# A change to a kernel

A Trainium2 kernel in Tile. Each change is traced through the code before it is run; then its result is given, and at the end why.

## The inputs

From the reference program:

~~~python
D_MODEL = 1024
BATCH = 1
SEQ = 2048
DEPTH = 1
GRID_W = 64
CTX_LEN = 256
D_S5 = D_MODEL // 2
D_CONF = D_MODEL - D_S5
D_MIX = D_S5 + D_CONF
S5_GROUP = 16
S5_GROUPS = D_S5 // S5_GROUP
S5_STATE = 64
CONV_K = 31
FFN_K = 3
D_FF = 2816
N_MOD = 6
EPS = 1e-6
LN_EPS = 1e-5
DT_MIN = 1e-3
DT_MAX = 1e-1
C_STD = 0.5
kernel_name = "hymba_style_s5_conformer_dit_block"
_drawn_inputs = setup_inputs
def setup_inputs(seed: int = 0) -> dict:
    key = jax.random.key(seed)
    ks = jax.random.split(key, 32)
    nrm = jax.random.normal
    G, P = S5_GROUPS, S5_STATE
    lam_im0 = math.pi * jnp.arange(P, dtype=jnp.float32)
    return {
        "x": nrm(ks[0], (BATCH, SEQ, D_MODEL), jnp.float32),
        "c": nrm(ks[1], (BATCH, D_MODEL), jnp.float32),
        "ctx": nrm(ks[2], (BATCH, CTX_LEN, D_MODEL), jnp.float32),
        "c_ctx": nrm(ks[3], (D_MODEL,), jnp.float32),
        "norm1_g": 1.0 + 0.05 * nrm(ks[4], (DEPTH, D_MODEL)),
        "norm2_g": 1.0 + 0.05 * nrm(ks[5], (DEPTH, D_MODEL)),
        "w_mod": 0.5 * D_MODEL ** -0.5 * nrm(ks[6], (DEPTH, D_MODEL, N_MOD * D_MODEL)),
        "b_mod": 0.02 * nrm(ks[7], (DEPTH, N_MOD * D_MODEL)),
        "w_in": D_MODEL ** -0.5 * nrm(ks[8], (DEPTH, D_MODEL, D_S5 + 2 * D_CONF)),
        "s5_lam_re": -0.5 + 0.01 * nrm(ks[9], (DEPTH, 2, G, P)),
        "s5_lam_im": lam_im0 + 0.01 * nrm(ks[10], (DEPTH, 2, G, P)),
        "s5_log_dt": jax.random.uniform(ks[11], (DEPTH, 2, G), minval=math.log(DT_MIN), maxval=math.log(DT_MAX)),
        "s5_b_re": (2 * S5_GROUP) ** -0.5 * nrm(ks[12], (DEPTH, 2, G, P, S5_GROUP)),
        "s5_b_im": (2 * S5_GROUP) ** -0.5 * nrm(ks[13], (DEPTH, 2, G, P, S5_GROUP)),
        "s5_c_re": C_STD * nrm(ks[14], (DEPTH, 2, G, S5_GROUP, P)),
        "s5_c_im": C_STD * nrm(ks[15], (DEPTH, 2, G, S5_GROUP, P)),
        "s5_d": nrm(ks[16], (DEPTH, D_S5)),
        "w_glu": D_S5 ** -0.5 * nrm(ks[17], (DEPTH, D_S5, D_S5)),
        "b_glu": 0.02 * nrm(ks[18], (DEPTH, D_S5)),
        "conf_w": CONV_K ** -0.5 * nrm(ks[19], (DEPTH, CONV_K, D_CONF)),
        "conf_b": 0.02 * nrm(ks[20], (DEPTH, D_CONF)),
        "conf_ln_g": 1.0 + 0.05 * nrm(ks[21], (DEPTH, D_CONF)),
        "conf_ln_b": 0.02 * nrm(ks[22], (DEPTH, D_CONF)),
        "w_out": D_MIX ** -0.5 * nrm(ks[23], (DEPTH, D_MIX, D_MODEL)),
        "ffn_w_up": D_MODEL ** -0.5 * nrm(ks[24], (DEPTH, D_MODEL, 2 * D_FF)),
        "ffn_conv_w": FFN_K ** -0.5 * nrm(ks[25], (DEPTH, FFN_K, D_FF)),
        "ffn_conv_b": 0.02 * nrm(ks[26], (DEPTH, D_FF)),
        "ffn_w_down": D_FF ** -0.5 * nrm(ks[27], (DEPTH, D_FF, D_MODEL)),
        "final_g": 1.0 + 0.05 * nrm(ks[28], (D_MODEL,)),
    }
def setup_inputs(seed=0):
    import zlib
    import numpy as np
    out = dict(_drawn_inputs(seed))
    spreads = {}
    factors = {'ctx': 7.474,
     'c_ctx': 8.0,
     'norm1_g': 6.747,
     'norm2_g': 3.493,
     'b_mod': 2.806,
     's5_lam_re': 8.0,
     'b_glu': 8.0,
     'conf_b': 8.0,
     'conf_ln_g': 7.629,
     'conf_ln_b': 8.0,
     'ffn_conv_b': 8.0}
    for name, (base, spread) in spreads.items():
        noise = np.random.default_rng([zlib.crc32(name.encode()), seed]).standard_normal(out[name].shape)
        drawn = base * np.exp(spread * noise) if base else spread * noise
        out[name] = __import__('jax').numpy.asarray(drawn.astype(out[name].dtype))
    for name, factor in factors.items():
        out[name] = (out[name] * factor).astype(out[name].dtype)
    return out
~~~

## The kernel

This version passes the check below. Parts that the changes do not touch are left out, as marked.

~~~python
from contextlib import ExitStack
import numpy as np
import concourse.bass as bass
import concourse.tile as tile
from concourse import mybir
from concourse._compat import with_exitstack
FT = mybir.dt.float32
FR = mybir.dt.float32r
I32 = mybir.dt.int32
AF = mybir.ActivationFunctionType
OP = mybir.AluOpType
PSUM = bass.MemoryType.PSUM
DRAM = bass.MemoryType.DRAM
D = 1024
KT = 8
NQ = 4
TQ = 512
NG = 32
# ... lines 19 to 21 left out
NL = 128
NC_ = 16
NK = NL + NC_
NKX = NK + NC_
NF = 22
W = 64
CK = 31
# ... lines 29 to 37 stand in the diff
COLS = {}
_o = 0
for _n, _w in (("c2", 16), ("bmod", 48), ("n1", 8), ("n2", 8), ("fg", 8), ("bglu", 4), ("cw", 4 * CK),
               ("cb", 4), ("lg", 4), ("lb", 4), ("fw", NF * 3), ("fb", NF)):
    COLS[_n] = (_o, _w)
    _o += _w
NCOL = _o
@with_exitstack
def tile_block(ctx, tc, xl, cxl, wmod, cols, s5p, dcol, eye, win, wglu, wout, wup, wdn, out):
    nc = tc.nc
# ... lines 48 to 61 stand in the diff
        return pp_["ax"].tile([128, 512], FT, name="ax")
    def ps_fl():
        return pp_["fl"].tile([128, 512], FT, name="fl")
    U_d = dr.tile([NG, 16, 16, NK], FT, name="U_d")
    KC_d = dr.tile([NB, 128, 496], FT, name="KC_d")
    WI_d = dr.tile([2, NB, 128, GB * 256], FT, name="WI_d")
# ... lines 68 to 75 stand in the diff
    SY.dma_start(cl, cols)
    def col(n, i=None):
        o, w = COLS[n]
        return cl[:, o:o + w] if i is None else cl[:, o + i:o + i + 1]
    ident = const.tile([128, 128], FT, name="ident")
# ... lines 81 to 83 left out
    on1k = const.tile([128, 128], FT, name="on1k")
    V.memset(on1k, 1.0 / 1024)
    on512 = const.tile([128, 128], FT, name="on512")
    V.memset(on512, 1.0 / 512)
# ... lines 88 to 112 stand in the diff
    scw = const.tile([128, KT, 32], FT, name="scw")
    V.memset(scw, 0.0)
    A.activation(sc2, col("c2"), AF.Silu)
    V.tensor_copy(scw[:, :, 0:2], sc2.rearrange("p (k v) -> p k v", v=2))
    def mod_block(n, pool, fill=False):
        ps = ps_fl() if fill else ps_ax()
# ... lines 119 to 125 stand in the diff
                j = kt % 4
                TE.matmul(ps[32 * j:32 * j + 32, :], lhsT=scw[:, kt, :], rhs=wr[:, k2, :], start=(kt < 4),
                          stop=(kt >= 4), tile_position=(0, 32 * j), skip_group_check=True)
        mr = pool.tile([128, 512], FT, name="mr", bufs=1)
        A.copy(mr, ps)
        pt = ps_fl() if fill else ps_ax()
        for b in range(4):
            TE.transpose(pt[:, b * 128:b * 128 + 128], mr[:, b * 128:b * 128 + 128], ident)
        src = pt.rearrange("p (b j r) -> p b r j", b=4, j=4)[:, :, 0:2, :]
        m = mod[:, 4 * n:4 * n + 4, :]
        V.tensor_reduce(m, src, axis=mybir.AxisListType.X, op=OP.add)
        V.tensor_tensor(m, m, col("bmod")[:, 4 * n:4 * n + 4].unsqueeze(2).to_broadcast([128, 4, 2]), op=OP.add)
    def scale_rows(i, g, blk, v):
        V.scalar_tensor_tensor(gs[:, i, :], mod[:, blk:blk + 8, v], 1.0, col(g), op0=OP.add, op1=OP.mult)
    def split_w(wr, n=1024, tag="w", bufs=None, eng=None):
        h = wp.tile([128, 1024], FR, name=tag + "H", bufs=bufs)
        l = wp.tile([128, 1024], FR, name=tag + "L", bufs=bufs)
# ... lines 143 to 145 left out
    def load_w(src, tag="w", bufs=None, eng=None):
        wr = wp.tile([128, 1024], FT, name="wr", bufs=4)
        SY.dma_start(wr, src)
        return split_w(wr, 1024, tag, bufs, eng)
    def mm3(ps, wh, wl, xh, xlo, first, last):
        TE.matmul(ps, lhsT=wh, rhs=xh, start=first, stop=False)
        TE.matmul(ps, lhsT=wh, rhs=xlo, start=False, stop=False)
        TE.matmul(ps, lhsT=wl, rhs=xh, start=False, stop=last)
    rt = ExitStack()
    cg = rt.enter_context(tc.tile_pool(name="cg", bufs=2, side="right", reuse_waits="tile"))
    tw = ExitStack()
    tbw = tw.enter_context(tc.tile_pool(name="tbw", bufs=1, side="right", reuse_waits="tile"))
    p1 = ExitStack()
    xr_p = p1.enter_context(tc.tile_pool(name="xr_p", bufs=8, reuse_waits="tile"))
    sm = p1.enter_context(tc.tile_pool(name="sm", bufs=2, reuse_waits="tile"))
    tb = p1.enter_context(tc.tile_pool(name="tb", bufs=1, reuse_waits="tile"))
    def xload(q):
        n, nk = (256, 4) if q is None else (512, 2)
        src = cxl if q is None else xl[q]
        r = []
        for h in range(KT // nk):
            t = xr_p.tile([128, nk, n], FT, name="xr")
# ... lines 168 to 172 left out
        acc = sm.tile([128, nk, n], FT, name="acc", bufs=1)
        A.activation(acc, xs[0], AF.Square)
        for t in xs[1:]:
            sq = sm.tile([128, nk, n], FT, name="sq", bufs=1)
            A.activation(sq, t, AF.Square)
            V.tensor_tensor(acc, acc, sq, op=OP.add)
        ms = ps_ax()
# ... lines 180 to 182 left out
    def xapply(xs, n, rb, gi, shb, v, spill=None):
        nk = KT // len(xs)
        H = xp.tile([128, KT, 512], FR, name="xH")
        L = xp.tile([128, KT, 512], FR, name="xL")
        for i, t in enumerate(xs):
            for k in range(nk):
                kt = i * nk + k
                sh = mod[:, shb + kt, v:v + 1]
# ... lines 191 to 198 left out
            if spill is not None:
                ks = slice(i * nk, (i + 1) * nk)
                A.copy(H[:, ks, :], t)
                V.tensor_tensor(L[:, ks, :], t, H[:, ks, :].bitcast(FT), op=OP.subtract)
                SY.dma_start(X_d[spill, :, ks, :], t)
# ... lines 204 to 227 stand in the diff
    SY.dma_start(sp, s5p[:, :192])
    xc = xload(None)
    for n in (2, 3):
        mod_block(n, sm)
# ... lines 232 to 249 left out
    def ts(o, i, s1, s2, o0, o1=None):
# ... lines 251 to 256 left out
        V.tensor_tensor(o, a, b, op=op)
        return o
    def stt(o, a, s, b, o0, o1):
        V.scalar_tensor_tensor(o, a, s, b, op0=o0, op1=o1)
# ... lines 261 to 280 left out
    n_, r_ = tiny(), tiny()
# ... lines 282 to 289 left out
    A.activation(sh_, r_, AF.Sin, scale=0.5)
# ... lines 291 to 320 left out
        tv = tmp.rearrange("p g c -> p (g c)")[:, :n * 64].rearrange("p (n g) -> p n g", n=n)
# ... lines 322 to 333 left out
    BA = tbw.tile([128, 66, 16], FT, name="BA")
# ... lines 335 to 340 left out
    tt(BA[:, 0:64, :], b1, bc16(qr), OP.mult)
    tt(tmp, b2, bc16(t1), OP.mult)
    tt(BA[:, 0:64, :], BA[:, 0:64, :], tmp, OP.add)
    tt(BB, b2, bc16(t2), OP.mult)
# ... lines 345 to 361 stand in the diff
    tv_ = ExitStack()
    tbv = tv_.enter_context(tc.tile_pool(name="tbv", bufs=1, side="right", reuse_waits="tile"))
    tu_ = ExitStack()
    tbu = tu_.enter_context(tc.tile_pool(name="tbu", bufs=1, side="right", reuse_waits="tile"))
    def win_tab(d, gb, engs):
        g0 = d * 32 + gb * GB
        wt = tbu.tile([128, 1024], FT, name="wt", bufs=1)
        for i, g2 in enumerate((g0, g0 + 2)):
            eng = engs[i]
# ... lines 371 to 391 left out
        ps = ps_fl()
# ... lines 393 to 423 left out
    def s5_pass(x, q):
        H, L = x
# ... lines 426 to 428 left out
        for j in range(4):
            wh, wl = load_w(win[j], eng=P)
            whv = wh.rearrange("p (k m) -> p k m", k=KT)
            wlv = wl.rearrange("p (k m) -> p k m", k=KT)
            u = tb.tile([128, T, 32], FT, name="ut", bufs=2)
            ps = ps_mm()
            for k in range(KT):
# ... lines 436 to 442 stand in the diff
        av = ac.rearrange("p (r w) -> p r w", w=W)
        gv = gt.rearrange("p (r w) -> p r w", w=W)
# ... lines 445 to 451 stand in the diff
            pt = cf.tile([128, 512], FT, name="pt", bufs=2)
            ln = W - abs(d)
            tv = pt[:, :8 * ln].rearrange("p (r w) -> p r w", w=ln)
            A.activation(tv, gv[:, :, max(0, d):W - max(0, -d)], AF.Copy, scale=cw[:, 15 + d:16 + d])
            o = pv[:, :, max(0, -d):W - max(0, d)]
            P.tensor_tensor(o, o, tv, op=OP.add)
        for d in ds[:30 - NP]:
            yield
            o = av[:, :, max(0, -d):W - max(0, d)]
            i = gv[:, :, max(0, d):W - max(0, -d)]
# ... lines 462 to 482 stand in the diff
                wlv = wl.rearrange("p (k m) -> p k m", k=KT)
                ps = ps_mm()
                for k in range(KT):
                    mm3(ps, whv[:, k], wlv[:, k], H[:, k, :], L[:, k, :], k == 0, k == KT - 1)
                pp.append(ps)
# ... lines 488 to 494 stand in the diff
        for _ in range(n):
            t = next(tabs)
            win_tab(t // 8, t % 8, (V, V))
# ... lines 498 to 503 left out
        X[q] = xapply(*x, rb, 0, 0, 0, q if q > 1 else None)
# ... lines 505 to 520 left out
    s5_pass(X[0], 0)
    s5_pass(X[1], 1)
    tu_.close()
# ... lines 524 to 534 stand in the diff
        wi = []
        for d in range(2):
            w_ = s_in.tile([128, GB, 2, 128], FT, name="wi", bufs=WB)
            SY.dma_start(w_.rearrange("p g k m -> p (g k m)"), WI_d[d, gb])
# ... lines 539 to 541 left out
        for i in range(2):
            a = gb * 2 + i
            for d in range(2):
                ps = ps_ax() if d == 0 else pp_["cv"].tile([128, 512], FT, name="cv")
                for ri in range(2):
                    for k in range(2):
                        for b in range(2):
                            sil = TE.matmul(ps[64 * b:64 * b + 64, ri * NK:(ri + 1) * NK],
                                      lhsT=wi[d][:, 2 * i + b, k, ri * 64:(ri + 1) * 64],
                                      rhs=u[:, k, 2 * i + b, :], start=(k == 0), stop=(k == 1),
# ... lines 552 to 561 stand in the diff
    cf = rt.enter_context(tc.tile_pool(name="cf", bufs=2, side="right", reuse_waits="tile"))
    sap = [list(q) for q in S[:, :, :, :, 0].ap]
    def sview(nf, rep=False, four=False):
        base = S[:, :, :, :, nf]
# ... lines 566 to 626 stand in the diff
            for k in range(2):
                TE.matmul(o, lhsT=u[:, k, 2 * i + g, NC_:NK], rhs=M[:, g, k, :], start=(k == 0),
                          stop=False)
            TE.matmul(o, lhsT=h0[:, g, :], rhs=wf[:, 0, g, 16:272], start=False, stop=False)
# ... lines 631 to 634 left out
        if a % 4 == 3:
            yv = yL[:, j % 2].rearrange("p a b -> p (a b)").rearrange("p (t e) -> p t e", t=T)
            yq = yH[:, j % 2].rearrange("p a b -> p (a b)").rearrange("p (h t k) -> p t h k", h=2, t=T)
            for t4 in range(4):
                pt = ps_ax()
                for t in range(4):
                    TE.transpose(pt[:, t * 128:(t + 1) * 128], yv[:, 4 * t4 + t, :], ident)
                A.activation(yq[:, 4 * t4:4 * t4 + 4], pt.rearrange("p (t h k) -> p t h k", t=4, h=2),
# ... lines 643 to 654 stand in the diff
        wr = wp.tile([128, 1024], FT, name="wr", bufs=4)
        SY.dma_start(wr, wglu[:, 2 * h:2 * h + 2, :].rearrange("p k m -> p (k m)"))
        wv = wr.rearrange("p (k m) -> p k m", k=2)
        A.copy(wgH[:, 2 * h:2 * h + 2, :], wv)
        V.tensor_tensor(wgL[:, 2 * h:2 * h + 2, :], wv, wgH[:, 2 * h:2 * h + 2, :].bitcast(FT), op=OP.subtract)
    yqs = {}
    def load_y(half):
        yq = gp.tile([128, 4, T, 64], FT, name="yq")
# ... lines 663 to 692 stand in the diff
        gL = gp.tile([128, 4, TQ], FR, name="gL")
        for j in range(4):
            h4 = gH[:, j, :].rearrange("p (k t) -> p k t", t=T)
# ... lines 696 to 726 stand in the diff
            for k in range(KT):
                mm3(ps, whv[:, k], wlv[:, k], mH[:, k], mL[:, k], k == 0, k == KT - 1)
            xb = lp.tile([128, TQ], FT, name="xb")
            SY.dma_start(xb, xl[q, :, m, :])
            V.scalar_tensor_tensor(xb, ps, mod[:, 16 + m, 0:1], xb, op0=OP.mult, op1=OP.add)
            SY.dma_start(H_d[q, :, m, :], xb)
# ... lines 733 to 846 stand in the diff
    def cols_of(v):
        return v.reshape(-1, 128).T
    x = f["x"][0].reshape(4, 512, 8, 128).transpose(0, 3, 2, 1)
    cx = f["ctx"][0].reshape(256, 8, 128).transpose(2, 1, 0)
    wmod = f["w_mod"][0].reshape(8, 128, 12, 512).transpose(2, 1, 0, 3)
    c2 = np.stack([f["c"][0], f["c_ctx"]], -1).reshape(8, 128, 2).transpose(1, 0, 2).reshape(128, 16)
    parts = dict(c2=c2, bmod=cols_of(f["b_mod"][0]), n1=cols_of(f["norm1_g"][0]), n2=cols_of(f["norm2_g"][0]),
                 fg=cols_of(f["final_g"]), bglu=cols_of(f["b_glu"][0]),
                 cw=f["conf_w"][0].reshape(31, 4, 128).transpose(2, 1, 0).reshape(128, 124),
                 cb=cols_of(f["conf_b"][0]), lg=cols_of(f["conf_ln_g"][0]), lb=cols_of(f["conf_ln_b"][0]),
                 fw=f["ffn_conv_w"][0].reshape(3, 22, 128).transpose(2, 1, 0).reshape(128, 66),
                 fb=cols_of(f["ffn_conv_b"][0]))
# ... lines 859 to 877 left out
def kernel(**inputs):
# ... lines 879 to 882 left out
    for name, a in _lay(inputs).items():
        a = np.ascontiguousarray(a)
        arrays[f"in_{name}"] = a
        args.append(nc.dram_tensor(f"in_{name}", a.shape, mybir.dt.from_np(a.dtype), kind="ExternalInput").ap())
    args.append(nc.dram_tensor("out_0", (4, 128, 8, 512), FT, kind="ExternalOutput").ap())
# ... lines 888 to 892 left out
~~~

## The check

Each version is built for the chip and then run in the instruction-level simulator with its race detector on. The run must end, and the outputs must be finite and agree with the reference within bounds. A version can fail by a data race, a semaphore race, a deadlock, NaN or inf, wrong values, a read of memory that it has not written, or a refusal by the build. The simulator fills memory that was never written with NaN and refuses most reads of bytes that still belong to an earlier tile. Tile gives a tile its slot at its first write; tiles of one tag take their slots in the order in which the code first writes them, while other ready work may be reordered; a deadlock over slots is found when the kernel is built. The race detector takes semaphore waits and drains, with what follows from them, as order. Queue order serves between TensorE's matmuls and transposes, except in the row-tile case below; on another engine it does not order a compute instruction's write after an earlier compute instruction's read, whatever the distance. It also counts as data races, when nothing orders them, two engines on one PSUM bank and 32-partition quadrant, reads included; two matmuls from different row tiles of one tiling mode into one bank and quadrant; and two Pool instructions in which different Q7 cores both read or both write the same 16 partitions, the cores being counted from each operand's start partition. A wait on an engine's compute instruction covers its earlier compute instructions. Most reads of SBUF or PSUM bytes last written under another tensor's name are refused, padding included.

## Change 1, to the kernel above

~~~diff
--- before.py
+++ after.py
@@ -29,9 +29,19 @@
 EPS = 1e-6
 LN_EPS = 1e-5
 NP = 10
-SC0 = 100
-PRE = 0
 UB = 2
+MB = (0, 1, 1, 1)
+MC = (1, 1, 1, 1)
+MD = (1, 0, 0, 0)
+ECS = "VPPPP"
+CG = 20
+CP = 6
+CS = 12
+KA = 14
+PJ = (0,) + (4,) * 9 + (0,) * 4
+KX = 9
+OP_ = 2
+EA = (None, None)
 WB = 4
 WV = (5, 9, 13)
 TB = (2, 5, 5, 4)
@@ -48,14 +58,16 @@
     V, A, P, TE, SY = nc.vector, nc.scalar, nc.gpsimd, nc.tensor, nc.sync
     const = ctx.enter_context(tc.tile_pool(name="const", bufs=1))
     dr = ctx.enter_context(tc.tile_pool(name="dr", bufs=1, space=DRAM))
-    xp = ctx.enter_context(tc.tile_pool(name="xp", bufs=2))
     wp = ctx.enter_context(tc.tile_pool(name="wp", bufs=2))
+    xps = ExitStack()
+    xp = xps.enter_context(tc.tile_pool(name="xp", bufs=2, reuse_waits="tile"))
     pp_ = {}
     pss = ExitStack()
     def psums(**kw):
         for k, v in kw.items():
             pp_[k] = pss.enter_context(tc.tile_pool(name="ps_" + k, bufs=v, space=PSUM, reuse_waits="tile"))
     psums(mm=3, ax=2, fl=1, cv=2)
+    EC = [{"V": V, "P": P}[e] for e in ECS]
     def ps_mm():
         return pp_["mm"].tile([128, 512], FT, name="mm")
     def ps_ax():
@@ -68,8 +80,7 @@
     WA_d = dr.tile([NB, 2, 128, 2, 2 * 272], FT, name="WA_d")
     Y_d = dr.tile([2, 4, 128, T * 64], FT, name="Y_d")
     G_d = dr.tile([NQ, 4, 128, TQ], FT, name="G_d")
-    W_d = dr.tile([NQ, 128, 4, TQ], FT, name="W_d")
-    V_d = dr.tile([NQ, 128, 4, TQ], FT, name="V_d")
+    M_d = dr.tile([NQ, 128, KT, TQ], FT, name="M_d")
     H_d = dr.tile([NQ, 128, KT, TQ], FT, name="H_d")
     X_d = dr.tile([NQ, 128, KT, TQ], FT, name="X_d")
     cl = const.tile([128, NCOL], FT, name="cl")
@@ -88,25 +99,30 @@
     epsc = const.tile([128, 2], FT, name="epsc")
     V.memset(epsc[:, 0:1], EPS)
     V.memset(epsc[:, 1:2], LN_EPS)
-    def rstd_bc(ms, n, pool, eps):
+    def rstd_col(ms, n, pool, eps, tag="vr", ps=ps_ax, st=None):
         nb = n // 128
-        vr = pool.tile([32, 512], FT, name="vr", bufs=1)
+        vr = pool.tile([128, 512], FT, name=tag, bufs=1)[:32]
         A.activation(vr[:, :n], ms[:32, :n], AF.Identity, bias=epsc[:32, eps:eps + 1])
-        pt = ps_ax()
+        pt = ps()
         for b in range(nb):
             TE.transpose(pt[:, b * 32:b * 32 + 32], vr[:, b * 128:b * 128 + 128], ident[:32, :32])
         v = pt[:, :nb * 32].rearrange("p (b r) -> p b r", r=32)[:, :, 0]
-        st = pool.tile([128, 3, 4], FT, name="stt")
+        if st is None:
+            st = pool.tile([128, 3, 4], FT, name="stt")
         r0, t0, sd = st[:, 0, :nb], st[:, 1, :nb], st[:, 2, :nb]
         A.activation(sd, v, AF.Sqrt)
         V.reciprocal(r0, sd)
         V.scalar_tensor_tensor(t0, r0, -0.5, v, op0=OP.mult, op1=OP.mult)
         V.tensor_tensor(t0, t0, r0, op=OP.mult)
         V.scalar_tensor_tensor(r0, t0, 1.5, r0, op0=OP.add, op1=OP.mult)
-        pb = ps_ax()
-        for b in range(nb):
-            TE.transpose(pb[:, b * 128:b * 128 + 128], st[:, 0, b:b + 1].to_broadcast([128, 128]), ident)
+        return r0
+    def bcast(r0, ps=ps_ax):
+        pb = ps()
+        for b in range(r0.shape[-1]):
+            TE.transpose(pb[:, b * 128:b * 128 + 128], r0[:, b:b + 1].to_broadcast([128, 128]), ident)
         return pb
+    def rstd_bc(ms, n, pool, eps, tag="vr", ps=ps_ax):
+        return bcast(rstd_col(ms, n, pool, eps, tag, ps), ps)
     mod = const.tile([128, 48, 2], FT, name="mod")
     gs = const.tile([128, 3, KT], FT, name="gs")
     sc2 = const.tile([128, 16], FT, name="sc2")
@@ -119,7 +135,10 @@
         if not fill:
             big = xp.tile([128, KT, 512], FT, name="xH" if n % 2 == 0 else "xL")
         for h in range(4):
-            wr = pool.tile([128, 2, 512], FT, name="mw", bufs=2) if fill else big[:, 2 * h:2 * h + 2, :]
+            if fill:
+                wr = wp.tile([128, 1024], FT, name="wr", bufs=4).rearrange("p (k n) -> p k n", k=2)
+            else:
+                wr = big[:, 2 * h:2 * h + 2, :]
             SY.dma_start(wr, wmod[n, :, 2 * h:2 * h + 2, :])
             for k2 in range(2):
                 kt = 2 * h + k2
@@ -204,24 +223,18 @@
         return H, L
     def xhat(xs, n, gi, shb, v, spill=None):
         return xapply(xs, n, xstat(xs, n), gi, shb, v, spill)
-    def xhat_again(q, sh=None, eng=None):
+    def split_load(src, eng, H, L):
+        for h in range(4):
+            xr = wp.tile([128, 1024], FT, name="wr", bufs=4).rearrange("p (k n) -> p k n", k=2)
+            SY.dma_start(xr, src[:, 2 * h:2 * h + 2, :])
+            ks = slice(2 * h, 2 * h + 2)
+            A.copy(H[:, ks, :], xr)
+            (eng or V).tensor_tensor(L[:, ks, :], xr, H[:, ks, :].bitcast(FT), op=OP.subtract)
+        return H, L
+    def xhat_again(q, eng=None):
         H = xp.tile([128, KT, 512], FR, name="xH")
         L = xp.tile([128, KT, 512], FR, name="xL")
-        for h in range(4):
-            xr = wp.tile([128, 2, 512], FT, name="wr", bufs=4)
-            SY.dma_start(xr, X_d[q, :, 2 * h:2 * h + 2, :])
-            if sh is None:
-                ks = slice(2 * h, 2 * h + 2)
-                A.copy(H[:, ks, :], xr)
-                (eng or V).tensor_tensor(L[:, ks, :], xr, H[:, ks, :].bitcast(FT), op=OP.subtract)
-            else:
-                for k in range(2):
-                    kt = 2 * h + k
-                    b = mod[:, sh + kt, 0:1]
-                    A.activation(H[:, kt, :], xr[:, k, :], AF.Identity, bias=b)
-                    V.scalar_tensor_tensor(L[:, kt, :], xr[:, k, :], b, H[:, kt, :].bitcast(FT), op0=OP.add,
-                                           op1=OP.subtract)
-        return H, L
+        return split_load(X_d[q], eng, H, L)
     s5 = ExitStack()
     s5r = s5.enter_context(tc.tile_pool(name="s5r", bufs=1, side="right", reuse_waits="tile"))
     sp = s5r.tile([128, 3 * 64], FT, name="sp")
@@ -345,17 +358,23 @@
     tt(tmp, b1, bc16(qi), OP.mult)
     tt(BB, BB, tmp, OP.subtract)
     ts(c1, c1, sg[:, 1:2], None, OP.mult)
-    CF = const.tile([128, 2, 2, 32], FT, name="CF")
-    cfv = CF.rearrange("p t d (r a) -> p t d r a", r=2)
+    CF = const.tile([128, 3, 2, 2, 32], FT, name="CF")
+    cfv = CF.rearrange("p l t d (a r) -> p l t d a r", r=2)
     for b in range(2):
         rows = slice(64 * b, 64 * b + 64)
         vr_ = LR[rows, 16, :].rearrange("p (d a b) -> p d a b", d=2, b=2)[:, :, :, b]
         vi_ = LI[rows, 16, :].rearrange("p (d a b) -> p d a b", d=2, b=2)[:, :, :, b]
-        V.tensor_copy(cfv[rows, 0, :, 0, :], vr_)
-        V.tensor_copy(cfv[rows, 0, :, 1, :], vr_)
-        V.tensor_copy(cfv[rows, 1, :, 0, :], vi_)
-        V.tensor_scalar(cfv[rows, 1, :, 1, :], vi_, -1.0, None, op0=OP.mult)
-    dg = const.tile([16, NG, 16], FT, name="dg")
+        V.tensor_copy(cfv[rows, 0, 0, :, :, 0], vr_)
+        V.tensor_copy(cfv[rows, 0, 0, :, :, 1], vr_)
+        V.tensor_copy(cfv[rows, 0, 1, :, :, 0], vi_)
+        V.tensor_scalar(cfv[rows, 0, 1, :, :, 1], vi_, -1.0, None, op0=OP.mult)
+    for l in range(2):
+        r_, i_, r2, i2 = CF[:, l, 0], CF[:, l, 1], CF[:, l + 1, 0], CF[:, l + 1, 1]
+        V.tensor_tensor(r2, r_, r_, op=OP.mult)
+        V.tensor_tensor(i2, i_, i_, op=OP.mult)
+        V.tensor_tensor(r2, r2, i2, op=OP.subtract)
+        V.scalar_tensor_tensor(i2, r_, 2.0, i_, op0=OP.mult, op1=OP.mult)
+    dg = tbw.tile([16, NG, 16], FT, name="dg")
     V.tensor_tensor(dg, ident[:16, :16].unsqueeze(1).to_broadcast([16, NG, 16]),
                     dc.unsqueeze(2).to_broadcast([16, NG, 16]), op=OP.mult)
     s5.close()
@@ -436,7 +455,7 @@
                 mm3(ps[:, :n], whv[:, k], wlv[:, k], H[:, k, :n], L[:, k, :n], k == 0, k == KT - 1)
             A.copy(u[:, ::-1, :nk], ps[:, :n].rearrange("p (k s) -> p s k", s=T))
             SY.dma_start(U_d[8 * j:8 * j + 8, :, :, o:o + nk].rearrange("g c s k -> (g c) s k"), u[:, :, :nk])
-    def conv_ops(j, q):
+    def conv_ops(j, q, pa):
         gt = cf.tile([128, 512], FT, name="ci", bufs=2)
         SY.dma_start(gt, G_d[q, j])
         ac = pp_["cv"].tile([128, 512], FT, name="cv")
@@ -445,7 +464,6 @@
         cw = col("cw")[:, j * CK:(j + 1) * CK]
         A.activation(ac, gt, AF.Identity, bias=col("cb", j), scale=cw[:, 15:16])
         ds = [d * sgn for d in range(1, 16) for sgn in (1, -1)]
-        pa = cf.tile([128, 512], FT, name="pa", bufs=2)
         pv = pa.rearrange("p (r w) -> p r w", w=W)
         P.memset(pa, 0.0)
         for d in ds[30 - NP:]:
@@ -462,21 +480,49 @@
             V.scalar_tensor_tensor(o, i, cw[:, 15 + d:16 + d], o, op0=OP.mult, op1=OP.add)
         yield
         V.tensor_tensor(pa, ac, pa, op=OP.add)
-        A.dma_start(V_d[q, :, j, :], pa)
     def conv_all():
         for q in range(NQ):
+            a = cf.tile([128, 4, TQ], FT, name="la", bufs=2)
             for j in range(4):
-                for _ in conv_ops(j, q):
+                for _ in conv_ops(j, q, a[:, j, :]):
                     yield q
+            for _ in layer_norm(q, a):
+                yield q
+    def layer_norm(q, a):
+        def col_mean(f):
+            ts_ = cf.tile([128, TQ], FT, name="lsum", bufs=1)
+            P.tensor_tensor(ts_, f(0), f(1), op=OP.add)
+            for j in (2, 3):
+                P.tensor_tensor(ts_, ts_, f(j), op=OP.add)
+            mu = ps_fl()
+            TE.matmul(mu, lhsT=on512, rhs=ts_, start=True, stop=True)
+            return mu
+        def sq(j):
+            t = cf.tile([128, TQ], FT, name="pt", bufs=2)
+            A.activation(t, a[:, j, :], AF.Square)
+            return t
+        mu = col_mean(lambda j: a[:, j, :])
+        yield
+        V.tensor_tensor(a, a, mu.unsqueeze(1).to_broadcast([128, 4, TQ]), op=OP.subtract)
+        rb = rstd_bc(col_mean(sq), TQ, cf, 1, "lsum", ps_fl)
+        yield
+        V.tensor_tensor(a, a, rb.unsqueeze(1).to_broadcast([128, 4, TQ]), op=OP.mult)
+        for j in range(4):
+            A.activation(a[:, j, :], a[:, j, :], AF.Silu, bias=col("lb", j), scale=col("lg", j))
+        SY.dma_start(M_d[q, :, 4:8, :], a)
+    cv_q = [0]
+    def conv_steps(n):
+        with tc.issue_after(last.ins):
+            for _ in range(n):
+                cv_q[0] = next(conv, NQ)
     def conv_upto(q):
-        with tc.issue_after(last.ins):
-            for v in conv:
-                if v > q:
-                    break
-    def conf_block(j, xs, half):
-        wv = load_w(win[4 + j], eng=P if half else V)
-        wg = load_w(win[8 + j], eng=P if half else V)
-        for qi_, (H, L) in enumerate(xs):
+        while cv_q[0] <= q:
+            conv_steps(1)
+    def conf_block(j, qs, eng):
+        wv = load_w(win[4 + j], eng=eng)
+        wg = load_w(win[8 + j], eng=eng)
+        for q in qs:
+            H, L = X[q]
             pp = []
             for wh, wl in (wv, wg):
                 whv = wh.rearrange("p (k m) -> p k m", k=KT)
@@ -488,7 +534,7 @@
             g = cg.tile([128, 512], FT, name="sgm", bufs=2)
             A.activation(g, pp[1], AF.Sigmoid)
             V.tensor_tensor(g, pp[0], g, op=OP.mult)
-            SY.dma_start(G_d[2 * half + qi_, j], g)
+            SY.dma_start(G_d[q, j], g)
     X = {}
     tabs = iter(range(16))
     def tables(n):
@@ -524,11 +570,30 @@
     p1.close()
     p2 = ExitStack()
     sS = p2.enter_context(tc.tile_pool(name="sS", bufs=1, reuse_waits="tile"))
-    S = sS.tile([128, 2, 2, 16, NK], FT, name="S")
+    S = sS.tile([128, 2, 16, 2, NK], FT, name="S")
     st_ = p2.enter_context(tc.tile_pool(name="st_", bufs=2, reuse_waits="tile"))
     def load_u(u, gb):
         for a in range(2):
             SY.dma_start(u[:, a], U_d[4 * gb:4 * gb + 4, 8 * a:8 * a + 8].rearrange("g c s k -> (c s) g k"))
+    def sweep(pool, d, a0, na, lvl, o0, st, m):
+        def at(n):
+            f = n if d == 0 else NK - 1 - n
+            base = S[:, d, a0:a0 + na, :, f]
+            z = [list(q) for q in base.ap]
+            return base, z, [st if d == 0 else -st, m]
+        nx = 2 * na
+        ob, oz, om = at(o0)
+        ib, iz, im = at(o0 - (1 << lvl))
+        src = bass.AP(tensor=ib.tensor, offset=ib.offset, ap=[iz[0], [0, 2], [iz[2][0], nx], im])
+        dst3 = bass.AP(tensor=ob.tensor, offset=ob.offset, ap=[oz[0], [oz[2][0], nx], om])
+        dst4 = bass.AP(tensor=ob.tensor, offset=ob.offset, ap=[oz[0], oz[1], oz[2], om])
+        pt = pool.tile([128, 2, nx, m], FT, name="bp", bufs=1)
+        qt = pool.tile([128, nx, m], FT, name="bq", bufs=1)
+        c = CF[:, lvl, :, d, 2 * a0:2 * a0 + nx].unsqueeze(3).to_broadcast([128, 2, nx, m])
+        V.tensor_tensor(pt, c, src, op=OP.mult)
+        V.tensor_tensor(qt, pt[:, 0], dst3, op=OP.add)
+        sw = pt[:, 1].rearrange("p (a r) m -> p a r m", r=2)[:, :, ::-1, :]
+        V.tensor_tensor(dst4, qt.rearrange("p (a r) m -> p a r m", r=2), sw, op=OP.add)
     st2 = ExitStack()
     s_in = st2.enter_context(tc.tile_pool(name="s_in", bufs=4, reuse_waits="tile"))
     for gb in range(NB):
@@ -552,10 +617,13 @@
                                       tile_position=(0, 64 * b), skip_group_check=True)
                 pv = ps[:, :2 * NK].rearrange("p (r k) -> p r k", r=2)
                 if d == 0:
-                    A.copy(S[:, d, :, a, :], pv)
+                    A.copy(S[:, d, a, :, :], pv)
                 else:
-                    V.tensor_copy(S[:, d, :, a, :NL], pv[:, :, NC_:])
-                    V.tensor_copy(S[:, d, :, a, NL:], pv[:, :, :NC_])
+                    V.tensor_copy(S[:, d, a, :, :NL], pv[:, :, NC_:])
+                    V.tensor_copy(S[:, d, a, :, NL:], pv[:, :, :NC_])
+        for d in range(2):
+            sweep(s_in, d, 2 * gb, 2, 0, 1, 2, 71)
+            sweep(s_in, d, 2 * gb, 2, 1, 3, 4, 35)
     st2.close()
     tv_.close()
     tw.close()
@@ -566,61 +634,58 @@
         stp = sap[1][0] + (NK - 1 - nf) - nf
         dims = [sap[0]] + ([[0, 2]] if rep else []) + [[stp, 2]] + ([sap[2], sap[3]] if four else [[sap[3][0], 32]])
         return bass.AP(tensor=base.tensor, offset=base.offset, ap=dims)
-    steps = []
     scb = ps_ax()
     CFp = scb[:, 0:128].rearrange("p (t d x) -> p t d x", t=2, d=2)
-    V.tensor_copy(CFp, CF)
-    for n in range(1, NK - 1):
-        pt = scb[:, 128 + 128 * (n % 2):256 + 128 * (n % 2)].rearrange("p (t d x) -> p t d x", t=2, d=2)
+    V.tensor_copy(CFp, CF[:, 2])
+    for j in range(1, 35):
+        n = 4 * j + 3
+        pt = scb[:, 128 + 128 * (j % 2):256 + 128 * (j % 2)].rearrange("p (t d x) -> p t d x", t=2, d=2)
         qt = st_.tile([128, 2, 32], FT, name="sc_q")
-        steps.append(V.tensor_tensor(pt, CFp, sview(n - 1, True), op=OP.mult))
+        V.tensor_tensor(pt, CFp, sview(n - 4, True), op=OP.mult)
         V.tensor_tensor(qt, pt[:, 0], sview(n), op=OP.add)
-        sw = pt[:, 1].rearrange("p d (r a) -> p d r a", r=2)[:, :, ::-1, :]
-        last = V.tensor_tensor(sview(n, four=True), qt.rearrange("p d (r a) -> p d r a", r=2), sw, op=OP.add)
-    conf_block(0, [X[0], X[1]], 0)
+        sw = pt[:, 1].rearrange("p d (a r) -> p d a r", r=2)[:, :, :, ::-1]
+        last = V.tensor_tensor(sview(n, four=True), qt.rearrange("p d (a r) -> p d a r", r=2), sw, op=OP.add)
+    mx_ = ExitStack()
+    smx = mx_.enter_context(tc.tile_pool(name="smx", bufs=1, side="right", reuse_waits="tile"))
+    mb = iter(range(4, 12))
+    def mods(n):
+        for _ in range(n):
+            mod_block(next(mb), smx, True)
+    conf_block(0, (0, 1), EC[0])
     with tc.issue_after(sil.ins):
         for j in range(1, 4):
-            conf_block(j, [X[0], X[1]], 0)
+            mods(MB[j])
+            conf_block(j, (0, 1), EC[1])
     conv = conv_all()
-    for _ in range(PRE):
-        next(conv)
-    for n in range(SC0, NK - 2):
-        with tc.issue_after(steps[n].ins):
-            next(conv)
-    X[2] = xhat_again(2, None, P)
-    X[3] = xhat_again(3, None, P)
-    for j in range(4):
-        conf_block(j, [X[2], X[3]], 1)
-    mx_ = ExitStack()
-    smx = mx_.enter_context(tc.tile_pool(name="smx", bufs=1, side="right", reuse_waits="tile"))
-    for n in range(4, 12):
-        mod_block(n, smx, True)
-    scale_rows(2, "n2", 32, 0)
     so = p2.enter_context(tc.tile_pool(name="so", bufs=3, reuse_waits="tile"))
     yH = xp.tile([128, 2, 4, 512], FT, name="xH")
     yL = xp.tile([128, 2, 4, 512], FT, name="xL")
     for a in range(16):
         gb, i = a // 2, a % 2
+        if i == 0:
+            for d in range(2):
+                sweep(so, d, a, 2, 1, 17, 4, 32)
+                sweep(so, d, a, 2, 0, 16, 2, 64)
         wf = so.tile([128, 2, 2, 272], FT, name="wo", bufs=2)
         SY.dma_start(wf.rearrange("p d g e -> p d (g e)"), WA_d[gb, i])
         if i == 0:
             u = so.tile([128, 2, GB, NK], FT, name="u", bufs=2)
             load_u(u, gb)
-        M = so.tile([128, 2, 2, 256], FT, name="M", bufs=3)
+        M = so.tile([128, 2, 2, 256], FT, name="M", bufs=2)
         for g in range(2):
             for k in range(2):
                 o = 32 * (2 * i + g) + 8 * k
                 base = KC_d[gb, o:o + 8, 0:256]
                 ap = [list(z) for z in base.ap]
                 SY.dma_start(M[:, g, k, :], bass.AP(tensor=base.tensor, offset=base.offset, ap=[ap[0], [16, 16], ap[1]]))
-        h0 = so.tile([128, 2, NL], FT, name="hr0")
+        h0 = so.tile([128, 2, NL], FT, name="hr0", bufs=2)
         for ri in range(2):
             for b in range(2):
-                P.tensor_copy(h0[ri * 64:ri * 64 + 64, b, :], S[b * 64:b * 64 + 64, 0, ri, a, NC_ - 1:NC_ - 1 + NL])
-        h1 = so.tile([128, 2, NL], FT, name="hr1")
+                A.copy(h0[ri * 64:ri * 64 + 64, b, :], S[b * 64:b * 64 + 64, 0, a, ri, NC_ - 1:NC_ - 1 + NL])
+        h1 = so.tile([128, 2, NL], FT, name="hr1", bufs=2)
         for ri in range(2):
             for b in range(2):
-                A.copy(h1[ri * 64:ri * 64 + 64, b, :], S[b * 64:b * 64 + 64, 1, ri, a, 1:1 + NL])
+                A.copy(h1[ri * 64:ri * 64 + 64, b, :], S[b * 64:b * 64 + 64, 1, a, ri, 1:1 + NL])
         ps = ps_ax()
         for g in range(2):
             o = ps[:, g * 256:(g + 1) * 256]
@@ -643,12 +708,15 @@
                              AF.Gelu_apprx_tanh)
             for h in range(2):
                 SY.dma_start(Y_d[h, j], yH[:, j % 2].rearrange("p a b -> p (a b)")[:, h * 1024:(h + 1) * 1024])
+    X[2] = xhat_again(2, EC[2])
+    for j in range(4):
+        mods(MC[j])
+        conf_block(j, (2,), EC[3])
     conv_upto(0)
-    mx_.close()
     p2.close()
     p3 = ExitStack()
     gp = p3.enter_context(tc.tile_pool(name="gp", bufs=1, reuse_waits="tile"))
-    lp = p3.enter_context(tc.tile_pool(name="lp", bufs=2, reuse_waits="tile"))
+    X[3] = xhat_again(3)
     wgH = gp.tile([128, 4, 512], FR, name="wgH")
     wgL = gp.tile([128, 4, 512], FR, name="wgL")
     for h in range(2):
@@ -663,30 +731,7 @@
         for j in range(4):
             SY.dma_start(yq[:, j].rearrange("p t k -> p (t k)"), Y_d[half, j])
         yqs[half] = yq
-    def mix_ln(q, mH, mL):
-        a = lp.tile([128, 4, TQ], FT, name="la", bufs=1)
-        SY.dma_start(a, V_d[q])
-        sm_ = lp.tile([128, 2, TQ], FT, name="lsum", bufs=1)
-        P.tensor_tensor(sm_, a[:, 0:2, :], a[:, 2:4, :], op=OP.add)
-        P.tensor_tensor(sm_[:, 0], sm_[:, 0], sm_[:, 1], op=OP.add)
-        mu = ps_ax()
-        TE.matmul(mu, lhsT=on512, rhs=sm_[:, 0], start=True, stop=True)
-        V.tensor_tensor(a, a, mu.unsqueeze(1).to_broadcast([128, 4, TQ]), op=OP.subtract)
-        sq = lp.tile([128, 2, TQ], FT, name="lsq", bufs=1)
-        A.activation(sq, a[:, 2:4, :], AF.Square)
-        sm_ = lp.tile([128, 2, TQ], FT, name="lsum", bufs=1)
-        A.activation(sm_, a[:, 0:2, :], AF.Square)
-        P.tensor_tensor(sm_, sm_, sq, op=OP.add)
-        P.tensor_tensor(sm_[:, 0], sm_[:, 0], sm_[:, 1], op=OP.add)
-        va = ps_ax()
-        TE.matmul(va, lhsT=on512, rhs=sm_[:, 0], start=True, stop=True)
-        rb = rstd_bc(va, TQ, lp, 1)
-        V.tensor_tensor(a, a, rb.unsqueeze(1).to_broadcast([128, 4, TQ]), op=OP.mult)
-        for j in range(4):
-            A.activation(a[:, j, :], a[:, j, :], AF.Silu, bias=col("lb", j), scale=col("lg", j))
-        A.copy(mH[:, 4:8, :], a)
-        V.tensor_tensor(mL[:, 4:8, :], a, mH[:, 4:8, :].bitcast(FT), op=OP.subtract)
-    def mix_glu(q, mH, mL):
+    def mix_glu(q):
         yq = yqs[q // 2]
         yv = yq[:, :, :, 32 * (q % 2):32 * (q % 2) + 32].rearrange("p j t k -> p j k t")
         gH = gp.tile([128, 4, TQ], FR, name="gH")
@@ -696,31 +741,27 @@
             A.copy(h4, yv[:, j])
             V.tensor_tensor(gL[:, j, :].rearrange("p (k t) -> p k t", t=T), yv[:, j], h4.bitcast(FT), op=OP.subtract)
         for m in range(4):
-            ps = ps_ax()
+            ps = ps_mm()
             for k in range(4):
                 mm3(ps, wgH[:, k, m * 128:(m + 1) * 128], wgL[:, k, m * 128:(m + 1) * 128], gH[:, k], gL[:, k],
                     k == 0, k == 3)
-            z = lp.tile([128, TQ], FT, name="gz")
+            if m % 2 == 0:
+                z2 = gp.tile([128, 2, TQ], FT, name="gz", bufs=2)
+            z = z2[:, m % 2, :]
             A.activation(z, ps, AF.Sigmoid, bias=col("bglu", m))
             V.tensor_tensor(z.rearrange("p (k t) -> p k t", t=T), z.rearrange("p (k t) -> p k t", t=T), yv[:, m],
                             op=OP.mult)
-            A.copy(mH[:, m, :], z)
-            V.tensor_tensor(mL[:, m, :], z, mH[:, m, :].bitcast(FT), op=OP.subtract)
-    def norm2(q, acc, pool):
+            if m % 2 == 1:
+                SY.dma_start(M_d[q, :, m - 1:m + 1, :], z2)
+    rs = const.tile([128, NQ, 3, 4], FT, name="rs")
+    def norm2(q, acc):
         ms = ps_ax()
         TE.matmul(ms, lhsT=on1k, rhs=acc, start=True, stop=True)
-        rb = rstd_bc(ms, TQ, pool, 0)
-        for h in range(4):
-            xb = pool.tile([128, 2, TQ], FT, name="xn", bufs=2)
-            SY.dma_start(xb, H_d[q, :, 2 * h:2 * h + 2, :])
-            for k in range(2):
-                m = 2 * h + k
-                V.scalar_tensor_tensor(xb[:, k, :], xb[:, k, :], gs[:, 2, m:m + 1], rb, op0=OP.mult, op1=OP.mult)
-            SY.dma_start(X_d[q, :, 2 * h:2 * h + 2, :], xb)
+        rstd_col(ms, TQ, const, 0, "hacc", st=rs[:, q])
     def out_proj(q, mH, mL):
         acc = const.tile([128, TQ], FT, name="hacc")
         for m in range(KT):
-            wh, wl = load_w(wout[m], eng=P)
+            wh, wl = load_w(wout[m], eng=P if q < OP_ else V)
             whv = wh.rearrange("p (k m) -> p k m", k=KT)
             wlv = wl.rearrange("p (k m) -> p k m", k=KT)
             ps = ps_mm()
@@ -733,114 +774,196 @@
             if m == 0:
                 A.activation(acc, xb, AF.Square)
             else:
-                sq = lp.tile([128, TQ], FT, name="hsq")
+                sq = lp.tile([128, TQ], FT, name="hsq", bufs=1)
                 A.activation(sq, xb, AF.Square)
                 P.tensor_tensor(acc, acc, sq, op=OP.add)
-        return acc
+            if m == KT - 1:
+                norm2(q, acc)
+            yield
     load_y(0)
-    mx = {}
     for q in range(NQ):
-        mx[q] = (xp.tile([128, KT, 512], FR, name="xH"), xp.tile([128, KT, 512], FR, name="xL"))
         if q == 2:
             load_y(1)
-        mix_glu(q, *mx[q])
-        mix_ln(q, *mx[q])
-        if q >= 1:
-            norm2(q - 1, out_proj(q - 1, *mx[q - 1]), lp)
-        conv_upto(q + 1)
-    acc3 = out_proj(3, *mx[3])
+        mix_glu(q)
+        mods(MD[q])
+        conf_block(q, (3,), EC[4])
+        conv_steps(CG)
+    scale_rows(2, "n2", 32, 0)
+    mx_.close()
     p3.close()
+    xps.close()
+    xs = ctx.enter_context(tc.tile_pool(name="xs", bufs=1, reuse_waits="tile"))
+    fp = ctx.enter_context(tc.tile_pool(name="fp", bufs=3, reuse_waits="tile"))
+    lps = ExitStack()
+    lp = lps.enter_context(tc.tile_pool(name="lp", bufs=2, reuse_waits="tile"))
+    pre = [xs.tile([128, KT, 512], FR, name=f"x{n}{t}") for t in "HL" for n in (1, 0)]
+    first = {1: (pre[0], pre[2]), 0: (pre[1], pre[3])}
+    def slot(n):
+        return first.pop(n, None) or [xs.tile([128, KT, 512], FR, name=f"x{n}{t}") for t in "HL"]
+    def take(g, n=4):
+        for _ in range(n):
+            next(g, None)
+    def stage():
+        return fp.tile([128, 2, TQ], FT, name="xr", bufs=2)
+    def mix_load(q, H, L):
+        for h in range(4):
+            xr = stage()
+            SY.dma_start(xr, M_d[q, :, 2 * h:2 * h + 2, :])
+            ks = slice(2 * h, 2 * h + 2)
+            A.copy(H[:, ks, :], xr)
+            V.tensor_tensor(L[:, ks, :], xr, H[:, ks, :].bitcast(FT), op=OP.subtract)
+            yield
+    def proj_all():
+        for q in range(NQ):
+            x = slot(1)
+            for _ in mix_load(q, *x):
+                if q:
+                    yield
+            yield from out_proj(q, *x)
+    def xhat2(q, n):
+        xq[q] = H, L = slot(n)
+        rb = fp.tile([128, TQ], FT, name="rb", bufs=1)
+        A.copy(rb, bcast(rs[:, q, 0, :]))
+        for h in range(4):
+            xr = stage()
+            SY.dma_start(xr, H_d[q, :, 2 * h:2 * h + 2, :])
+            for k in range(2):
+                m = 2 * h + k
+                b = mod[:, 24 + m, 0:1]
+                V.scalar_tensor_tensor(xr[:, k, :], xr[:, k, :], gs[:, 2, m:m + 1], rb, op0=OP.mult, op1=OP.mult)
+                A.activation(H[:, m, :], xr[:, k, :], AF.Identity, bias=b)
+                V.scalar_tensor_tensor(L[:, m, :], xr[:, k, :], b, H[:, m, :].bitcast(FT), op0=OP.add,
+                                       op1=OP.subtract)
+            yield
+    dn, hid, xq, hh = {}, {}, {}, {}
+    def up_w(i, e):
+        return load_w(wup[i], eng=e), load_w(wup[NF + i], eng=e)
+    def up_d(i, e):
+        dH = fp.tile([128, 1024], FR, name="dH")
+        dL = fp.tile([128, 1024], FR, name="dL")
+        wr = wp.tile([128, 1024], FT, name="wr", bufs=4)
+        SY.dma_start(wr, wdn[i])
+        A.copy(dH, wr)
+        e.tensor_tensor(dL, wr, dH.bitcast(FT), op=OP.subtract)
+        dn[i] = (dH, dL)
+    def up(i, wv, wg, q):
+        H, L = xq[q]
+        pp = []
+        for wh, wl in (wg, wv):
+            whv = wh.rearrange("p (k m) -> p k m", k=KT)
+            wlv = wl.rearrange("p (k m) -> p k m", k=KT)
+            ps = ps_mm()
+            for k in range(KT):
+                mm3(ps, whv[:, k], wlv[:, k], H[:, k, :], L[:, k, :], k == 0, k == KT - 1)
+            pp.append(ps)
+        pg, pv = pp
+        cw = col("fw")[:, i * 3:i * 3 + 3]
+        t = fp.tile([128, TQ], FT, name="ft", bufs=2)
+        A.activation(t, pg, AF.Identity, bias=col("fb", i), scale=cw[:, 1:2])
+        tv = t.rearrange("p (r w) -> p r w", w=W)
+        pv3 = pg.rearrange("p (r w) -> p r w", w=W)
+        V.scalar_tensor_tensor(tv[:, :, 1:], pv3[:, :, :-1], cw[:, 0:1], tv[:, :, 1:], op0=OP.mult, op1=OP.add)
+        V.scalar_tensor_tensor(tv[:, :, :-1], pv3[:, :, 1:], cw[:, 2:3], tv[:, :, :-1], op0=OP.mult, op1=OP.add)
+        A.activation(t, t, AF.Silu)
+        V.tensor_tensor(t, t, pv, op=OP.mult)
+        hH = fp_[q % 2].tile([128, TQ], FR, name="hH", bufs=3)
+        hL = fp_[q % 2].tile([128, TQ], FR, name="hL", bufs=3)
+        A.copy(hH, t)
+        V.tensor_tensor(hL, t, hH.bitcast(FT), op=OP.subtract)
+        hid[i, q] = (hH, hL)
+    def down(i0, q):
+        for m in range(KT):
+            ps = ps_ax()
+            for n, i in enumerate((i0, i0 + 1)):
+                dH, dL = dn[i]
+                ms = slice(m * 128, (m + 1) * 128)
+                mm3(ps, dH[:, ms], dL[:, ms], *hid[i, q], n == 0, n == 1)
+            h = hh[q][:, m, :]
+            V.scalar_tensor_tensor(h, ps, mod[:, 40 + m, 0:1], h, op0=OP.mult, op1=OP.add)
+    def ffn(i, qs, e=(None, None), dn_=True):
+        ws = up_w(i, e[0])
+        up_d(i, e[1] or V)
+        for q in qs:
+            up(i, *ws, q)
+            if q not in hh:
+                hh[q] = fp_[q % 2].tile([128, KT, TQ], FT, name="hq", bufs=1)
+                SY.dma_start(hh[q], H_d[q])
+        if i % 2 == 1 and dn_:
+            for q in qs:
+                down(i - 1, q)
+    def final(q):
+        ac = fe.tile([128, TQ], FT, name="fac", bufs=1)
+        for m in range(KT):
+            h = hh[q][:, m, :]
+            if m == 0:
+                A.activation(ac, h, AF.Square)
+            else:
+                sq = fe.tile([128, TQ], FT, name="fsq", bufs=2)
+                A.activation(sq, h, AF.Square)
+                V.tensor_tensor(ac, ac, sq, op=OP.add)
+            A.activation(h, h, AF.Copy, scale=col("fg", m))
+        ms = ps_ax()
+        TE.matmul(ms, lhsT=on1k, rhs=ac, start=True, stop=True)
+        rb = rstd_bc(ms, TQ, fe, 0)
+        for n in range(4):
+            for m in (2 * n, 2 * n + 1):
+                h = hh[q][:, m, :]
+                V.tensor_tensor(h, h, rb, op=OP.mult)
+            SY.dma_start(out[q, :, 2 * n:2 * n + 2, :], hh[q][:, 2 * n:2 * n + 2, :])
+    fp_ = {0: fp}
+    conv_upto(0)
+    proj = proj_all()
+    for _ in range(KT):
+        next(proj)
+        conv_steps(CP)
+    take(xhat2(0, 0))
+    xg = None
+    for i in range(KA):
+        conv_steps(CS)
+        ffn(i, (0,), EA)
+        take(proj, PJ[i])
+        if i == KX:
+            conv_upto(NQ - 1)
+            take(proj, 99)
+            xg = xhat2(1, 1)
+        elif xg:
+            take(xg, 1)
+    lps.close()
     rt.close()
     pss.close()
     psums(mm=4, ax=4)
-    fp = ctx.enter_context(tc.tile_pool(name="fp", bufs=2, reuse_waits="tile"))
-    for half in range(2):
-        xs, hh = [xhat_again(2 * half, 24)], []
-        hid = {}
-        def up_w(i):
-            wv = load_w(wup[i])
-            wg = load_w(wup[NF + i])
-            return wv, wg
-        def up_d(i):
-            dH = fp.tile([128, 1024], FR, name="dH", bufs=3)
-            dL = fp.tile([128, 1024], FR, name="dL", bufs=3)
-            wr = wp.tile([128, 1024], FT, name="wr", bufs=4)
-            SY.dma_start(wr, wdn[i])
-            A.copy(dH, wr)
-            V.tensor_tensor(dL, wr, dH.bitcast(FT), op=OP.subtract)
-            hH = fp.tile([128, 1024], FR, name="hH", bufs=3)
-            hL = fp.tile([128, 1024], FR, name="hL", bufs=3)
-            hid[i] = (dH, dL, hH, hL)
-        def up(i, wv, wg, qs):
-            dH, dL, hH, hL = hid[i]
-            for qi_ in qs:
-                H, L = xs[qi_]
-                pp = []
-                for wh, wl in (wg, wv):
-                    whv = wh.rearrange("p (k m) -> p k m", k=KT)
-                    wlv = wl.rearrange("p (k m) -> p k m", k=KT)
-                    ps = ps_mm()
-                    for k in range(KT):
-                        mm3(ps, whv[:, k], wlv[:, k], H[:, k, :], L[:, k, :], k == 0, k == KT - 1)
-                    pp.append(ps)
-                pg, pv = pp
-                cw = col("fw")[:, i * 3:i * 3 + 3]
-                t = fp.tile([128, TQ], FT, name="ft", bufs=2)
-                A.activation(t, pg, AF.Identity, bias=col("fb", i), scale=cw[:, 1:2])
-                tv = t.rearrange("p (r w) -> p r w", w=W)
-                pv3 = pg.rearrange("p (r w) -> p r w", w=W)
-                V.scalar_tensor_tensor(tv[:, :, 1:], pv3[:, :, :-1], cw[:, 0:1], tv[:, :, 1:], op0=OP.mult, op1=OP.add)
-                V.scalar_tensor_tensor(tv[:, :, :-1], pv3[:, :, 1:], cw[:, 2:3], tv[:, :, :-1], op0=OP.mult,
-                                       op1=OP.add)
-                A.activation(t, t, AF.Silu)
-                V.tensor_tensor(t, t, pv, op=OP.mult)
-                sl = slice(qi_ * 512, (qi_ + 1) * 512)
-                A.copy(hH[:, sl], t)
-                V.tensor_tensor(hL[:, sl], t, hH[:, sl].bitcast(FT), op=OP.subtract)
-        def down(i0):
-            for qi_ in range(2):
-                sl = slice(qi_ * 512, (qi_ + 1) * 512)
-                for m in range(KT):
-                    ps = ps_ax()
-                    for n, i in enumerate((i0, i0 + 1)):
-                        dH, dL, hH, hL = hid[i]
-                        ms = slice(m * 128, (m + 1) * 128)
-                        mm3(ps, dH[:, ms], dL[:, ms], hH[:, sl], hL[:, sl], n == 0, n == 1)
-                    h = hh[qi_][:, m, :]
-                    V.scalar_tensor_tensor(h, ps, mod[:, 40 + m, 0:1], h, op0=OP.mult, op1=OP.add)
-        for i in range(NF):
-            ws = up_w(i)
-            up_d(i)
-            up(i, *ws, (0,))
-            if i == 0 and half == 0:
-                norm2(3, acc3, fp)
-            if i == 0:
-                xs.append(xhat_again(2 * half + 1, 24))
-            up(i, *ws, (1,))
-            if i == 0:
-                for q in (2 * half, 2 * half + 1):
-                    hq = fp.tile([128, KT, TQ], FT, name="hq")
-                    SY.dma_start(hq, H_d[q])
-                    hh.append(hq)
-            if i % 2 == 1:
-                down(i - 1)
-        for qi_ in range(2):
-            q = 2 * half + qi_
-            ac = fp.tile([128, TQ], FT, name="fac", bufs=1)
-            A.activation(ac, hh[qi_][:, 0, :], AF.Square)
-            for m in range(1, KT):
-                sq = fp.tile([128, TQ], FT, name="fsq", bufs=2)
-                A.activation(sq, hh[qi_][:, m, :], AF.Square)
-                V.tensor_tensor(ac, ac, sq, op=OP.add)
-            ms = ps_ax()
-            TE.matmul(ms, lhsT=on1k, rhs=ac, start=True, stop=True)
-            rb = rstd_bc(ms, TQ, fp, 0)
-            for h in range(4):
-                o = fp.tile([128, 2, TQ], FT, name="xn", bufs=2)
-                for k in range(2):
-                    m = 2 * h + k
-                    V.scalar_tensor_tensor(o[:, k, :], hh[qi_][:, m, :], col("fg", m), rb, op0=OP.mult, op1=OP.mult)
-                SY.dma_start(out[q, :, 2 * h:2 * h + 2, :], o)
+    fe = ctx.enter_context(tc.tile_pool(name="fe", bufs=2, reuse_waits="tile"))
+    fp_[1] = fe
+    for i in range(KA, NF):
+        ffn(i, (0, 1))
+    final(0)
+    xg = xhat2(2, 0)
+    for i in range(KA - 1):
+        ffn(i, (1,))
+        if KA // 2 <= i:
+            take(xg, 1)
+    take(xg)
+    ffn(KA - 1, (1,), dn_=False)
+    ws = up_w(0, None)
+    up_d(0, V)
+    up(0, *ws, 2)
+    xg = xhat2(3, 1)
+    take(xg)
+    down(KA - 2, 1)
+    final(1)
+    for q in (2, 3):
+        hh[q] = fp_[q % 2].tile([128, KT, TQ], FT, name="hq", bufs=1)
+        SY.dma_start(hh[q], H_d[q])
+    up(0, *ws, 3)
+    for i in range(1, NF - 1):
+        ffn(i, (2, 3))
+    i = NF - 1
+    ws = up_w(i, None)
+    up_d(i, V)
+    for q in (2, 3):
+        up(i, *ws, q)
+        down(i - 1, q)
+        final(q)
     pss.close()
 def _lay(i):
     f = {k: np.asarray(v) for k, v in i.items()}
~~~

### Trace

1. The diff, in order.
   - Constants: NP=10 stays, and CG=20, CP=6, CS=12, KA=14, PJ and KX=9 are new.
   - Pools: `xp` becomes closable.
   - DRAM: `W_d` and `V_d` go and `M_d` [NQ,128,KT,TQ] comes.
   - `rstd_bc` splits into `rstd_col` and `bcast`; `mod_block` fill now stages in `wr`.
   - `CF` gains three levels; `dg` moves to `tbw`.
   - `conv_ops` writes into the shared tile `la`; `layer_norm` joins the conv generator, on bank tag `fl`.
   - S is relaid as [128,2,16,2,NK], with `sweep` before and after a stride-4 scan.
   - `mix_glu` stores to `M_d[q,:,0:4]`, and `out_proj` becomes a generator.
   - The FFN is rewritten; `mix_load`, `proj_all`, `xhat2` and tags `x0H`..`x1L` are new.

2. Coefficients. Does squaring keep the signs? Level 0 holds re at both r, im at r=0 and -im at r=1. `r2` is re*re minus im*im for both r, and `i2` is 2*re*im with its sign kept. The reversed `sw` gives r=0 the product -im*S_im and r=1 the product im*S_re. That is the complex product, at powers 1, 2 and 4.

3. Scan coverage, with NK=144.
   - First sweeps: level 0 writes 1,3,..,141 from 0,2,..,140. Level 1 writes 3,7,..,139 from 1,5,..,137.
   - Serial, j=1..34: n=7,11,..,139 from n-4, so 3,7,..,139 become full prefixes.
   - Later sweeps: level 1 writes 17,21,..,141 from 15,19,..,139. Level 0 writes 16,18,..,142 from 15,17,..,141.
   - `h0` reads 15..142; `h1` reads f=1..128, which is n=142..15.

   Every position read is a full prefix. Positions 5, 9 and 13 stay partial and nothing reads them.

4. Patterns. `base.ap` is [part],[288,na],[144,2]. With na=2, `src` steps 144 over 4 rows, covering (a,r) in order. Each operand has at most three free dims, and each later step stays inside a partition's row of S. `sview` uses [144,32], or [288,16],[144,2] when `four` is set; `CFp` and `CF[:,2]` are both [128,2,2,32]. All of these are Vector operands with at most one PSUM input (`CFp`, `pt[:,0]` or `sw`), which the PSUM page of the Trainium skill requires.

5. Tag `fl`, one buffer. Can `layer_norm` hold it across a `mod_block`? `mods` run in MB[1..3] (3), MC (4) and MD[0] (1), eight blocks for 4..11. The seven of MB and MC precede `conv_upto(0)`. The one of MD[0] follows it, when the generator stands at the first yield of q=1 with no `fl` tile open. Inside `layer_norm` each `fl` tile is read before the next is written: `vr` copies `ms` out, the `Sqrt` and the small V ops read `pt`, then `pb` is written. Closed.

6. `hacc` in `const`, one buffer: `vr` takes the slot of `acc`. `vr`'s first write needs `ms`, and the `ms` matmul is the last reader of `acc`. `norm2` is called before the next `out_proj` allocates. Closed.

7. Space in the widest phase, in bytes.
   - `xs`: four of 16384 = 65536.
   - `fp`: dH/dL 24576, xr 8192, rb 2048, ft 4096, hH/hL 12288, hq 16384 = 67584.
   - `lp`: 6144.
   - `wp`: 32768.
   - `cf`: ci 4096, pt 4096, la 16384, lsum 2048, a small stt = about 26.8 K.
   - `cg`: 4096.
   - `const`: printed tiles near 8.3 K.

   The sum is about 211,000 against about 208 KiB. It fits on the printed lines. Lines 81 to 83 are left out, so the last kilobyte cannot be proved.

8. `M_d`: who writes it before `mix_load(q)` reads it? Channels 0:4 come from `mix_glu(q)`, all traced in the p3 loop. Channels 4:8 come from `SY.dma_start(M_d[q, :, 4:8, :], a)`, at the end of `layer_norm(q)`, so the conv generator must have passed q when `mix_load(q)` is traced. The yields per q: `for d in ds[:30 - NP]` has 20, plus one before the final add, so 21 per j and 84 for four j. `layer_norm` yields twice. That is 86 per q and 344 in all. The store for q is traced on the next() after the 86th yield of q: number 87 for q=0, 173 for q=1, 259 for q=2, 345 for q=3.

9. The count by phase. `conv_upto(0)` stops at the first value 1, number 87. The p3 loop adds 4*CG=80, giving 167. The loop of eight `next(proj)` adds 8*CP=48, giving 215. Those eight nexts consume q=0: `mix_load(0)` does not yield (`if q:`) and `out_proj` yields eight times. Its read of `M_d[0]` follows number 87. Good for q=0.

10. The FFN loop. Trip i runs `conv_steps(CS)`, then `ffn`, then `take(proj, PJ[i])`, with PJ[0]=0 and PJ[1..9]=4. Each q>0 costs 4 load yields plus 8 projection yields, three trips.
   - i=1: conv at 215+24=239, `mix_load(1)` traced; 173 is passed.
   - i=4: conv at 215+60=275, `mix_load(2)` traced; 259 is passed.
   - i=7: conv at 215+96=311, `mix_load(3)` traced; 345 is not passed.

   At 311 the generator is at step 53 of q=3, inside j=2, so `layer_norm(3)` has not been entered.

11. Does a line close it? `conv_upto(NQ - 1)` stands under `if i == KX`, i=9, after `take(proj, PJ[9])` has consumed the last four. By then `mix_load(3)` (i=7) and all of `out_proj(3)` (i=8, 9) are traced. Tile takes dependencies in the order the code traces them, so the later store becomes a write after the read, and no wait makes the load follow it. Trips h=2 and h=3 read `M_d[3,:,4:6]` and `M_d[3,:,6:8]`, which nothing has written: `M_d` is a one-buffer DRAM tile with no other writer of channels 4:8. The read is followed to the failure.

12. Remaining places. `G_d[2]` and `G_d[3]` are complete after the p3 loop, before conv passes number 172. `rs[:, 1]` is written by the q=1 projection at i=3, before `xhat2(1, 1)` at i=9. `H_d[0]` is written before `xhat2(0, 0)`.

13. Weighing. The early load of `M_d[3]` is fixed by the trace order and so occurs on every schedule. Space is tight but fits on what is printed. The unwritten bytes enter as NaN fill and would spread through `out_proj(3)`, but the read itself comes first. The forecast is a failure by a read of memory never written.

Verdict before the run: it reads memory that it has not written, or goes out of bounds (chance of passing: 5 in 100).

### Result

The version produced NaN or inf.

~~~text
NonfiniteError: M_d_84 has 131072 nan elements, 100%
~~~

## Trying a fix

Steps 10 and 11 found this fault. The 131072 NaN elements of `M_d_84` are one 128 x 2 x 512 load from `M_d`, matching `M_d[3, :, 4:6, :]` at h=2. A repair must trace `layer_norm(q)` before `mix_load(q)`; a guard in `proj_all` does so whatever the step constants.

~~~diff
--- before.py
+++ after.py
@@ -816,4 +816,5 @@
     def proj_all():
         for q in range(NQ):
+            conv_upto(q)
             x = slot(1)
             for _ in mix_load(q, *x):
~~~

For q=0, 1 and 2 the guard finds the generator already past q and adds nothing. For q=3 it traces steps 312 to 345, so the store of channels 4:8 precedes the load. Those steps need only `cf`, `cv` and `fl` slots, none held by the projection, and no tile is added. The later `conv_upto(NQ - 1)` does nothing. What remains is a fault that the NaN hid in the second half of the FFN. Chance of passing: 84 in 100.

The patched version passed the check.

The passing run confirms that the store of channels 4:8 now precedes its load, and bears out the forecast that no slot deadlock follows; the patched version was not run on a chip. The patch cures the fault. It gives up the spread of resumptions 312 to 345 over later trips, since they now stand together ahead of `mix_load(3)`. Moving `conv_upto(NQ - 1)` ahead of `take(proj, PJ[i])` at i=7 would be another place; no run tried it.

## Why change 1 failed

The deciding rule comes from the code: a load traced ahead of its only producer cannot wait for it, because the store can only be ordered after the load.

Before the change, `conv_upto(0)` stood ahead of p3 and each trip of its loop ended with `conv_upto(q + 1)`, so the stores to `V_d[q]` were traced before `mix_ln(q)` loaded them. A chip would be harmed too, since it would load whatever that DRAM held.

The trace in hindsight. The forecast of a failure, and of its cause, was right; the simulator reported the unwritten bytes as NaN in `M_d`, not as the read of unwritten memory that the verdict named. Steps 8 to 11 decided it, and their counts stand on recount.

Step 3 is false where it says of 5, 9 and 13 "nothing reads them": the first level 1 sweep reads 5, 9 and 13 to form 7, 11 and 15. Everything after that sweep, `h0` and `h1` included, leaves them alone, so the coverage result holds, and the patched version passed with the sweeps unchanged.

Step 7 rested on left-out lines for its last kilobyte; the failing version was built and got as far as running, which settles that doubt.

To carry over. When a store moves into a generator that is advanced by fixed step counts, count the yields up to the store and compare them with the steps taken before each load, the last index included. A catch-up call placed after the load does not help it.
